# A change to a kernel

A Trainium2 kernel in raw Bass. Each change is traced through the code before it is run; then its result is given, and at the end why.

## The inputs

From the reference program:

~~~python
D_MODEL = 1024
BATCH = 1
SEQ = 256
DEPTH = 2
D_MIX = D_MODEL
GROUP_W = D_MIX // 4
MLA_HEADS = 4
MLA_NOPE = 64
MLA_ROPE = 32
MLA_V = GROUP_W // MLA_HEADS
MLA_Q_LORA = 192
MLA_KV_LORA = 128
ML_HEADS = 4
ML_DH = GROUP_W // ML_HEADS
ML_CHUNK = 64
SC_CH = GROUP_W
SC_WIDTH = 3
DF_HEADS = 4
DF_V = GROUP_W // DF_HEADS
DF_DK = DF_V // 2
Q_BLOCK = 128
ROPE_THETA = 10000.0
N_EXPERTS = 16
N_GROUPS = 4
E_PER_GROUP = N_EXPERTS // N_GROUPS
TOPK_GROUPS = 1
TOP_K = 2
D_EXPERT = 256
DN_ALPHA = (2 * DEPTH) ** 0.25
DN_BETA = (8 * DEPTH) ** -0.25
LN_EPS = 1e-5
RMS_EPS = 1e-6
IN_SIZES = (
    MLA_Q_LORA, MLA_KV_LORA, MLA_ROPE,
    GROUP_W, GROUP_W, GROUP_W, ML_HEADS, ML_HEADS, GROUP_W,
    SC_CH, SC_CH, SC_CH,
    2 * DF_HEADS * DF_DK, 2 * DF_HEADS * DF_DK, DF_HEADS * DF_V,
)
IN_COLS = sum(IN_SIZES)
kernel_name = "hybrid_mla_mlstm_conv_diffattn_grouped_moe"
_drawn_inputs = setup_inputs
def setup_inputs(seed: int = 0) -> dict:
    key = jax.random.key(seed)
    ks = iter(jax.random.split(key, 32))
    f32 = jnp.float32
    L = DEPTH
    def nrm(shape, scale):
        return jax.random.normal(next(ks), shape, f32) * scale
    def gain(shape):
        return 1.0 + nrm(shape, 0.02)
    return {
        "x": nrm((BATCH, SEQ, D_MODEL), 1.0),
        "c": nrm((BATCH, D_MODEL), 1.0),
        "w_ada": nrm((L, D_MODEL, 6 * D_MODEL), 0.5 * D_MODEL ** -0.5),
        "b_ada": nrm((L, 6 * D_MODEL), 0.02),
        "w_in": nrm((L, D_MODEL, IN_COLS), D_MODEL ** -0.5),
        "mla_g_q": gain((L, MLA_Q_LORA)),
        "mla_g_kv": gain((L, MLA_KV_LORA)),
        "mla_w_uq": nrm((L, MLA_Q_LORA, MLA_HEADS * (MLA_NOPE + MLA_ROPE)), MLA_Q_LORA ** -0.5),
        "mla_w_ukv": nrm((L, MLA_KV_LORA, MLA_HEADS * (MLA_NOPE + MLA_V)), MLA_KV_LORA ** -0.5),
        "ml_b_i": nrm((L, ML_HEADS), 0.1),
        "ml_b_f": jnp.linspace(3.0, 6.0, ML_HEADS, dtype=f32)[None, :] + nrm((L, ML_HEADS), 0.1),
        "sc_w": nrm((L, SC_WIDTH, SC_CH), SC_WIDTH ** -0.5),
        "df_lq1": nrm((L, DF_DK), 0.1),
        "df_lk1": nrm((L, DF_DK), 0.1),
        "df_lq2": nrm((L, DF_DK), 0.1),
        "df_lk2": nrm((L, DF_DK), 0.1),
        "df_g": gain((L, DF_V)),
        "w_out": nrm((L, D_MIX, D_MODEL), DN_BETA * D_MIX ** -0.5),
        "ln1_g": gain((L, D_MODEL)),
        "ln1_b": nrm((L, D_MODEL), 0.02),
        "w_router": nrm((D_MODEL, N_EXPERTS), D_MODEL ** -0.5),
        "b_router": nrm((N_EXPERTS,), 0.01),
        "w1": nrm((L, N_EXPERTS, D_MODEL, D_EXPERT), D_MODEL ** -0.5),
        "w3": nrm((L, N_EXPERTS, D_MODEL, D_EXPERT), D_MODEL ** -0.5),
        "w2": nrm((L, N_EXPERTS, D_EXPERT, D_MODEL), DN_BETA * D_EXPERT ** -0.5),
        "ln2_g": gain((L, D_MODEL)),
        "ln2_b": nrm((L, D_MODEL), 0.02),
    }
def setup_inputs(seed=0):
    import zlib
    import numpy as np
    out = dict(_drawn_inputs(seed))
    spreads = {}
    factors = {'mla_g_q': 8.0,
     'mla_g_kv': 8.0,
     'mla_w_uq': 2.813,
     'ml_b_i': 3.382,
     'df_lq1': 5.457,
     'df_lk1': 4.554,
     'df_lq2': 8.0,
     'df_lk2': 6.02,
     'df_g': 8.0}
    for name, (base, spread) in spreads.items():
        noise = np.random.default_rng([zlib.crc32(name.encode()), seed]).standard_normal(out[name].shape)
        drawn = base * np.exp(spread * noise) if base else spread * noise
        out[name] = __import__('jax').numpy.asarray(drawn.astype(out[name].dtype))
    for name, factor in factors.items():
        out[name] = (out[name] * factor).astype(out[name].dtype)
    return out
~~~

## The kernel

This version passes the check below. Parts that the changes do not touch are left out, as marked.

~~~python
import math
from collections import namedtuple
from contextlib import ExitStack
import concourse.bass as bass
import numpy as np
from concourse import mybir
F32 = mybir.dt.float32
F32R = mybir.dt.float32r
BF16 = mybir.dt.bfloat16
I32 = mybir.dt.int32
ENG = mybir.EngineType
ALU = mybir.AluOpType
# ... lines 13 to 15 left out
D = 1024
S = 256
NT = S // P
KC = D // P
DEPTH = 2
# ... lines 21 to 24 left out
DK = 32
GW = 256
N_EXP, N_GRP = 16, 4
MOD_W = 32
F_EXP = 256
# ... lines 30 to 33 left out
W_IN_TILES = [(0, 256, "a"), (256, 96, "a2"), (2152, 256, "dq"), (2408, 256, "dk"), (2664, 256, "dv"),
              (1120, 264, "gates_o"), (864, 256, "mv"), (352, 256, "mq"), (608, 256, "mk"),
              (1384, 256, "cb"), (1640, 256, "cc"), (1896, 256, "ch")]
NW_IN = len(W_IN_TILES)
W_WIDTH = 264
W_HI = 3
# ... lines 40 to 46 stand in the diff
E_DOWN = (8, 9)
N_CHUNKS = 2 * N_EXP
E_WORDS = KC * F_EXP
ADA_W = 1024
# ... lines 51 to 68 stand in the diff
C_GQ, C_GKV, C_DFG, C_L, C_BI, C_BF, C_SC = 0, 192, 320, 384, 512, 513, 514
N_CUR = 520
K_COS, K_SIN, K_PRIO, K_LI = 0, 2 * ROPE, 4 * ROPE, 4 * ROPE + N_EXP
K_IOTA = K_LI + 2 * DEPTH
# ... lines 73 to 75 left out
MOE_SEMS = ("up_first silu_done h_ready h_turned ht_out yg_hi yg_lo turned_back from_act from_dve "
# ... lines 77 to 103 left out
def build(nc, a, out):
    ctx = ExitStack()
    with ctx:
# ... lines 107 to 110 left out
        bank = [ctx.enter_context(nc.psum_tensor(f"bank{i}", [P, 512], F32)) for i in range(8)]
# ... lines 112 to 132 left out
        gate_row = at("gate_row", [P, 2, D], gate_at)
# ... lines 134 to 150 left out
        ada_open = ada_ring + [at(f"ada_open{i}", [P, ADA_W], slots_at + 4 * slot_bytes + 4 * ADA_W * i)
                               for i in range(ADA_OPEN - ADA_SLOTS)]
        assert 4 * ADA_W * (ADA_OPEN - ADA_SLOTS) <= 3 * slot_bytes
        mod_acc = sb("mod_acc", [P, ADA_COLS])
# ... lines 155 to 165 left out
        c_col = sb("c_col", [P, KC])
# ... lines 167 to 214 left out
        ones = ident_mask[:, P:2 * P]
# ... lines 216 to 242 left out
        acc_zero = sem("acc_zero")
        acc_bias = sem("acc_bias")
        acc_bias_rest = sem("acc_bias_rest")
# ... lines 246 to 248 left out
        chunk_done, down_done = sem("chunk_done"), sem("down_done")
        ada_in_sem = [sem(f"ada_loaded{i}") for i in range(ADA_OPEN)]
        ada_free = sem("ada_free")
# ... lines 252 to 258 left out
        acc_first = sem("acc_first")
        acc_rest = sem("acc_rest")
        acc_last = sem("acc_last")
        mod_cols = sem("mod_cols")
        mcol_ready = sem("mcol_ready")
        var_ready = sem("var_ready")
# ... lines 265 to 273 left out
        z_out = sem("z_out")
# ... lines 275 to 290 left out
        qk_ready = sem("qk_ready")
        qk_t = sem("qk_t")
        qT_out = sem("qT_out")
        kT_out = sem("kT_out")
        lam_dots = sem("lam_dots")
        lam_exp = sem("lam_exp")
        rows_g = sem("rows_g")
        rows_g_out = sem("rows_g_out")
        cols2 = sem("cols2")
        s_done = sem("s_done")
        max_ready = sem("max_ready")
        p_act = sem("p_act")
        p_dve = sem("p_dve")
# ... lines 304 to 308 left out
        y_ready = sem("y_ready")
# ... lines 310 to 323 left out
        to_slot_ready = sem("to_slot_ready")
        sorted_done = sem("sorted_done")
# ... lines 326 to 338 stand in the diff
            "xn_hi_ready": 2, "xn_lo_ready": 2, "to_slot_ready": 1, "sorted_done": 8, "us_hi_out": 8,
            "us_diff": 8, "us_lo_out": 8, "gates_ready": 1, "e_hi_ready": N_CHUNKS, "e_lo_ready": N_CHUNKS, "chunk_done": N_CHUNKS,
            "down_done": N_EXP, "w_free": W_TILES,
        }
        def layer_view(l):
            def nth(of, n):
                return of, l * per_layer[of.name] + n
            return nth
# ... lines 347 to 351 left out
        for l in range(DEPTH):
            loads = [(("w", l, n), w_slot(l, n), 16) for n in range(W_TILES)]
            loads += [(("up", l, c), E_RAW[c % len(E_RAW)], 32) for c in range(N_CHUNKS)]
            loads += [(("down", l, e), E_DOWN[e % 2], 16) for e in range(N_EXP)]
            for what, slot, amount in loads:
                in_slot[slot] += amount
                arrivals[what] = slot_in[slot], in_slot[slot]
# ... lines 359 to 361 left out
        def _(sp):
            sp.dma_start(c_col[:], a["c"].rearrange("b (p k) -> (b p) k", k=KC)).then_inc(c_in, 16)
# ... lines 364 to 372 stand in the diff
                    slot, before = w_slot(l, n), layer_view(l - 1)
                    if slot in E_RAW:
                        sp.wait_ge(*before(chunk_done, max(c for c in range(N_CHUNKS) if E_RAW[c % len(E_RAW)] == slot) + 1))
                    else:
                        sp.wait_ge(*(before(down_done, N_EXP - 1) if slot == E_DOWN[0] else before(moe_done, 2 * NT)))
                elif n < NW_IN and n >= len(W_RAW[l]):
                    sp.wait_ge(*Y(w_free, n - len(W_RAW[l]) + 1))
                elif n >= NW_IN:
                    sp.wait_ge(*Y(w_free, max(q for q in range(NW_IN) if w_slot(l, n) in (w_slot(l, q), w_high(l, q))) + 1))
                if n < NW_IN:
                    c0, width, _ = W_IN_TILES[n]
                    src = a["w_in"].rearrange("l (p k) n -> l p k n", k=KC)[l, :, :, c0:c0 + width]
                else:
                    width = D // W_OUT_TILES
                    c0 = (n - NW_IN) * width
                    src = a["w_out"].rearrange("l (k p) n -> l p k n", p=P)[l, :, :, c0:c0 + width]
                sp.dma_start(w_ring[w_slot(l, n)][:, :, 0:width], src).then_inc(slot_in[w_slot(l, n)], 16)
# ... lines 390 to 396 stand in the diff
            sp.dma_start(b_rt[:], a["b_router"].unsqueeze(0).to_broadcast([P, N_EXP])).then_inc(const_in, 16)
            def load_up(l, c):
                Y = layer_view(l)
                slot, e, h = E_RAW[c % len(E_RAW)], c // 2, c % 2
                if c >= len(E_RAW):
                    sp.wait_ge(*Y(chunk_done, c - len(E_RAW) + 1))
                dst = e_ring[slot][:].rearrange("p (q k f) -> p q k f", q=2, f=F_EXP)
                for q, name in enumerate(("w1", "w3")):
                    sp.dma_start(dst[:, q, :, :], a[name].rearrange("l e (p k) f -> l e p k f", k=KC)[
                        l, e, :, h * KC // 2:(h + 1) * KC // 2, :]).then_inc(slot_in[slot], 16)
            def load_down(l, e):
                if e >= 2:
                    sp.wait_ge(*layer_view(l)(down_done, e - 1))
# ... lines 410 to 420 stand in the diff
                    load_w(l, 0)
# ... lines 422 to 446 stand in the diff
        @block.gpsimd
        def _(pool):
            nc.gpsimd.memset(mod_acc[:, 0:2 * D], 0.0).then_inc(acc_zero, 1)
            nc.gpsimd.memset(mod_acc[:, 2 * D:], 0.0).then_inc(acc_zero, 1)
# ... lines 451 to 457 left out
            def root(n, cols):
                pool.wait_ge(*Y(var_ready, n))
# ... lines 460 to 465 left out
                entry_root(t + 1, t)
# ... lines 467 to 485 stand in the diff
                        entry_root(NT * (l + 1) + (t + 1), t)
        @block.scalar
        def _(act):
            act.wait_ge(acc_zero, 1)
            act.dma_start(mod_acc[0:1, 0:2 * D], a["b_ada"][0:1, 0:2 * D]).then_inc(acc_bias, 16)
            act.wait_ge(c_in, 16)
            nc.scalar.activation(c_col[:], c_col[:], ACT.Silu).then_inc(c_ready, 1)
            act.wait_ge(acc_zero, 2)
            act.dma_start(mod_acc[0:1, 2 * D:], a["b_ada"][0:1, 2 * D:]).then_inc(acc_bias_rest, 16)
            def high_part(l, n):
                Y = layer_view(l)
                act.wait_ge(*arrivals["w", l, n])
                slot = w_high(l, n)
                if n >= W_HI:
                    act.wait_ge(*Y(z_done, 2 * (n - W_HI) + 2))
                elif l > 0:
                    last = max(c for c in range(N_CHUNKS) if E_HIGH[c % len(E_HIGH)] == slot)
# ... lines 503 to 506 left out
            def up_high(l, c):
                Y = layer_view(l)
                act.wait_ge(*arrivals["up", l, c])
                slot = E_HIGH[c % len(E_HIGH)]
# ... lines 511 to 515 left out
            def evict_x(first_bank, cols):
                for t in range(NT):
                    for k in range(KC if t == 0 and cols == 1 else KC // 2):
                        act.wait_ge(*Y(xt_done, (cols * NT + t) * KC + 4 * (k // 4) + 4))
                        act.wait_ge(*Y(mcol_ready, cols + 1))
                        c0 = (k % 4) * P
                        for dst in ((u_raw, u_hi) if cols == 0 else (uT,)):
                            ins = nc.scalar.activation(dst[:, k, t * P:(t + 1) * P],
                                                       bank[first_bank + 2 * t + k // 4][:, c0:c0 + P], ACT.Identity,
                                                       bias=mcol[:, cols, 0, k:k + 1], scale=mcol[:, cols, 1, k:k + 1])
                        ins.then_inc(ut_act, 1)
            for l in range(DEPTH):
                Y, M = layer_view(l), moe_sems[l]
                high_part(l, 0)
# ... lines 530 to 535 stand in the diff
                    param(cur[:, c0:c0 + n], a[name][l:l + 1, :].to_broadcast([P, n]))
# ... lines 537 to 539 left out
                for q, name in enumerate(("df_lq1", "df_lk1", "df_lq2", "df_lk2")):
# ... lines 541 to 577 left out
                for n, (_, width, kind) in enumerate(W_IN_TILES):
# ... lines 579 to 596 left out
                    if n == 11:
# ... lines 598 to 603 stand in the diff
                nc.scalar.activation(nr_em[:, 1, :, :], bank[3][:, 8:16].rearrange("p (t h) -> p t h", t=NT), ACT.Exp,
                                     scale=-1.0)
                nc.scalar.activation(nr_em[:, 0, :, :], bank[3][:, 0:8].rearrange("p (t h) -> p t h", t=NT), ACT.Copy,
                                     scale=-1.0).then_inc(rows_out, 1)
                for t in range(NT):
# ... lines 609 to 622 stand in the diff
                        act.wait_ge(*Y(max_ready, m + 1))
# ... lines 624 to 627 left out
                        nc.scalar.activation(prob[:, m % 3, P:384], src[:, P:384], ACT.Exp, bias=nmax[:, m, 1:2],
                                             accum_out=ssum[:, m, 1:2]).then_inc(p_act, 1)
                    else:
# ... lines 631 to 634 left out
                        if h >= 2:
                            act.wait_ge(*Y(p_dve, h - 1))
# ... lines 637 to 639 left out
                for n, (b, c0) in enumerate(((4, 0), (5, 6), (6, 2))):
# ... lines 641 to 650 stand in the diff
                    act.wait_ge(*Y(xn_ready, t + 1))
                    nc.scalar.activation(xn_hi[:, t, :], xn[:, t, :], ACT.Copy).then_inc(xn_hi_ready, 1)
# ... lines 653 to 657 left out
                ln_load(1, "ln2_b")
# ... lines 659 to 672 stand in the diff
                    if step:
                        act.wait_ge(M.h_ready, step)
                    nc.scalar.activation(silu[:], bank[b][:, 0:F_EXP], ACT.Silu).then_inc(M.silu_done, 1)
# ... lines 676 to 681 stand in the diff
                        for half in range(2):
                            nc.scalar.activation(yg_hi[:, half * 512:(half + 1) * 512], bank[6 + half][:, :],
                                                 ACT.Copy).then_inc(M.yg_hi, 1)
                    for e in range(N_EXP):
                        act.wait_ge(*Y(chunk_done, 2 * e + 2))
                        silu_out(e, 0 if e == 0 else 4)
                        if e == 0:
                            act.wait_ge(M.turned_back, 1)
                            nc.scalar.activation(from_slot[:, 0, :], bank[6][:, :], ACT.Copy).then_inc(M.from_act, 1)
                        if 2 * e + 3 < N_CHUNKS:
# ... lines 692 to 697 stand in the diff
                    group_out(N_GRP - 1)
                with act.If(crowded > 0):
                    for e in range(N_EXP):
                        act.wait_ge(M.up_first, e + 1)
                        silu_out(2 * e, 4)
                        turned_out(2 * e)
                        act.wait_ge(*Y(chunk_done, 2 * e + 2))
# ... lines 705 to 710 stand in the diff
                if l > DEPTH - 2:
                    for t in range(NT):
                        act.wait_ge(*Y(x_done, t + 1))
                        act.dma_start(out[0, t * P:(t + 1) * P, :], x_sb[:, t, :]).then_inc(out_done, 16)
# ... lines 715 to 731 stand in the diff
# ... lines 732 to 742 left out
            def evict_x(first_bank, cols, t):
                for k in range(KC // 2, KC):
                    dve.wait_ge(*Y(xt_done, (cols * NT + t + 1) * KC))
                    c0 = (k % 4) * P
# ... lines 747 to 769 left out
            def post_norm(t, gate, half_done, nth, ln_wait):
                for half in range(2):
                    half_done(t, half)
                    part = slice(half * 512, (half + 1) * 512)
# ... lines 774 to 801 left out
            def up_low(l, c):
                dve.wait_ge(*layer_view(l)(e_hi_ready, c + 1))
                slot = E_RAW[c % len(E_RAW)]
                V.tensor_tensor(e_lo[slot][:], e_ring[slot][:], e_hi[E_HIGH[c % len(E_HIGH)]][:].bitcast(F32),
                                ALU.subtract).then_inc(e_lo_ready, 1)
            for l in range(DEPTH):
                Y, M = layer_view(l), moe_sems[l]
                if l < 1:
# ... lines 810 to 818 stand in the diff
                    w_low(l, 1)
                dve.wait_ge(*Y(mod_cols, 1))
# ... lines 821 to 824 left out
                for t in range(NT):
                    evict_x(0, 0, t)
                    dve.wait_ge(*Y(ut_act, (t + 1) * KC // 2))
# ... lines 828 to 852 stand in the diff
                    for q, (c0, n) in enumerate(((0, Q_LORA), (Q_LORA, KV_LORA))):
                        z = zA[:, t, c0:c0 + n]
                        c1 = (2 * t + q) * Q_LORA
                        ins = V.tensor_tensor_reduce(out=t1[:, c1:c1 + n], in0=z, in1=z, scale=1.0 / n,
                                                     scalar=RMS_EPS, op0=ALU.mult, op1=ALU.add, accum_out=var[:, 2 * t + q:2 * t + q + 1])
                ins.then_inc(var_ready, 1)
                dve.wait_ge(*Y(var_ready, 1))
# ... lines 860 to 875 left out
                for q in range(2):
                    c0 = C_L + 2 * q * DK
# ... lines 878 to 914 left out
# ... lines 915 to 923 stand in the diff
                link(V.tensor_tensor(cuT[:, :, 2:S + 2], ccT, chT, ALU.mult))
                y = conv_y
                dve.wait_ge(*Y(qk_ready, 1))
# ... lines 927 to 1000 left out
                for m in range(NMAP + 2):
# ... lines 1002 to 1025 left out
                    if m == 12 + 2:
                        diff_out(1)
# ... lines 1028 to 1049 stand in the diff
                    V.tensor_tensor(xn_lo[:, t, :], xn[:, t, :], xn_hi[:, t, :].bitcast(F32), ALU.subtract).then_inc(xn_lo_ready, 1)
# ... lines 1051 to 1074 left out
                gst, get = gs.rearrange("p (t g) -> p t g", t=NT), ge.rearrange("p (t g) -> p t g", t=NT)
# ... lines 1076 to 1080 left out
                over, fits = rt[:, 251:252], rt[:, 252:253]
# ... lines 1082 to 1154 left out
                with dve.If(crowded < 1):
                    def group_out(g):
                        for half in range(2):
                            dve.wait_ge(M.yg_hi, 2 * g + half + 1)
                            part = slice(half * 512, (half + 1) * 512)
# ... lines 1160 to 1163 left out
                    for e in range(N_EXP):
                        hidden(e, gates_s[:, e:e + 1], 0 if e == 0 else 4)
                        if e == 0:
                            dve.wait_ge(M.turned_back, 2)
                            V.tensor_copy(from_slot[:, 1, :], bank[7][:, :]).then_inc(M.from_dve, 1)
                        if 2 * e + 3 < N_CHUNKS:
                            up_low(l, 2 * e + 3)
                        if e % 4 == 0 and e > 0:
# ... lines 1172 to 1178 stand in the diff
                    dve.wait_ge(*Y(gates_ready, 1))
                    for e in range(N_EXP):
                        for t in range(NT):
                            hidden(2 * e + t, gates[:, t, e:e + 1], 4)
                        if 2 * e + 3 < N_CHUNKS:
# ... lines 1184 to 1190 stand in the diff
                    post_norm(t, 1, lambda t, half: dve.wait_ge(*Y(moe_done, 2 * t + half + 1)), 7 + t,
                              lambda: dve.wait_ge(ln_in, 64 * l + 64)).then_inc(x_done, 1)
                    if l < DEPTH - 1:
# ... lines 1194 to 1200 left out
        def _(pe):
# ... lines 1202 to 1209 left out
            def mod_col(b, section, j):
                for k in range(KC):
                    cols = mod_acc[:, section * D + k:section * D + k + KC * (P - 1) + 1:KC]
                    c0 = (j * KC + k) * MOD_W
# ... lines 1214 to 1219 left out
            def turn_x(first_bank, t):
                for k in range(KC):
                    c0 = (k % 4) * P
                    pe.transpose(bank[first_bank + 2 * t + k // 4][:, c0:c0 + P], xn[:, t, k:k + KC * (P - 1) + 1:KC],
                                 ident).then_inc(xt_done, 1)
            def w_step(l, n, half):
# ... lines 1226 to 1228 left out
                hi, lo = w_hi[w_high(l, n)], w_lo[w_slot(l, n)]
# ... lines 1230 to 1237 left out
                for k in range(KC):
                    for q, (u, wt) in enumerate(((u_hi, hi), (u_hi, lo), (u_lo, hi))):
                        first, final = k == 0 and q == 0, k == KC - 1 and q == 2
# ... lines 1241 to 1296 left out
            def turn_qk():
                pe.wait_ge(*Y(qk_ready, 1))
# ... lines 1299 to 1301 left out
                for q, src in enumerate((qf, kf)):
                    for t in range(NT):
                        dst = bank[2 + t if q == 0 else t]
# ... lines 1305 to 1317 stand in the diff
            def scores(m):
                if m < 4:
                    q, k = qfT[:, m, :], kfT[:, m, :]
                    dst = bank[m % 4]
                    if m == 0:
                        pe.wait_ge(*Y(qT_out, 2))
                        pe.wait_ge(*Y(kT_out, 2))
# ... lines 1325 to 1360 left out
            def values(m):
                pe.wait_ge(*Y(pt_out, m + 1))
                pT = probT[:, m % 2, :]
                if m < 4:
                    v_ = [kvn[:, t, m * 2 * DV:(m + 1) * 2 * DV] for t in range(NT)]
                    at_col = m * 2 * DV
                elif m < 12:
                    j = m - 4
                    pair, q = divmod(j, 4)
                    v_ = [zD[:, t, 512 + pair * 2 * DV:512 + (pair + 1) * 2 * DV] for t in range(NT)]
                    at_col = q * 2 * DV - (DV if q >= 2 else 0)
                    if j == 0:
                        pe.wait_ge(*Y(y_ready, 1))
                    if j == 4:
                        pe.wait_ge(*Y(o_read, NT))
                else:
                    h = m - 12
                    v_ = [m_v[:, t, (h // 2) * 2 * DV:(h // 2 + 1) * 2 * DV] for t in range(NT)]
                    at_col = h * 2 * DV - (DV if h % 2 else 0)
                    if h == 0:
                        pe.wait_ge(*Y(o_read, 2 * NT))
                dst = [bank[6 + t][:, at_col:at_col + 2 * DV] for t in range(NT)]
                pe.matmul(dst[0], pT[:, 0:P], v_[0], start=True, stop=True)
                pe.matmul(dst[1], pT[:, P:S], v_[0], start=True, stop=False)
                pe.matmul(dst[1], pT[:, S:384], v_[1], start=False, stop=True).then_inc(pv_done, 1)
# ... lines 1386 to 1435 left out
            def sort_tokens():
                pe.wait_ge(*Y(xn_hi_ready, NT))
# ... lines 1438 to 1445 stand in the diff
                                           start=(q == 0 and t == 0), stop=(q == 1 and t == NT - 1))
                    mm.then_inc(sorted_done, 1)
            def expert_up(l, e, tile, b, step, first, done):
                if step > 1:
                    pe.wait_ge(M.h_ready, step)
# ... lines 1451 to 1455 left out
                for h in range(2):
                    c = 2 * e + h
                    hi, lo = [w[:].rearrange("p (q k f) -> p q k f", q=2, f=F_EXP)
# ... lines 1459 to 1518 left out
            for l in range(DEPTH):
                Y, M = layer_view(l), moe_sems[l]
# ... lines 1521 to 1539 left out
                        turn_rows()
# ... lines 1541 to 1547 stand in the diff
                    if 2 <= m < NMAP + 2:
                        turn_probs(m - 2)
                    if m >= 3:
                        values(m - 3)
# ... lines 1552 to 1556 left out
                for t in range(NT):
                    pe.wait_ge(*Y(xn_ready, t + 1))
                    turn_x(4, t)
                    if t == 0:
# ... lines 1561 to 1567 stand in the diff
                crowded = nc.values_load(path[0:1, 0:1], engines=[ENG.PE], min_val=0, max_val=1)
                with pe.If(crowded < 1):
# ... lines 1570 to 1573 left out
                    turn_hidden(0)
                    for e in range(1, N_EXP):
                        if e > 1:
                            expert_up(l, e, e // 4, 4, e, True, True)
                        g, j = divmod(e - 1, 4)
                        if j == 0:
                            if g > 0:
                                pe.wait_ge(M.yg_hi, 2 * g)
                                pe.wait_ge(M.yg_lo, 2 * g)
                            else:
                                pe.wait_ge(M.from_act, 1)
                                pe.wait_ge(M.from_dve, 1)
# ... lines 1586 to 1591 stand in the diff
                with pe.If(crowded > 0):
                    for e in range(N_EXP):
                        for t in range(NT):
                            step = 2 * e + t
                            if step:
                                pe.wait_ge(M.h_ready, step)
                            expert_up(l, e, t, 4, step, t == 0, t == 1)
                            if step:
# ... lines 1600 to 1605 stand in the diff
_INS = ["x", "c", "w_ada", "b_ada", "w_in", "mla_g_q", "mla_g_kv", "mla_w_uq", "mla_w_ukv", "ml_b_i", "ml_b_f",
# ... lines 1607 to 1621 left out
~~~

## The check

Each version is built for the chip and then run in the instruction-level simulator with its race detector on. The run must end, and the outputs must be finite and agree with the reference within bounds. A version can fail by a data race, a semaphore race, a deadlock, NaN or inf, wrong values, a read of memory that it has not written, or a refusal by the build. The simulator fills memory that was never written with NaN and refuses most reads of bytes that still belong to an earlier tile. The race detector takes semaphore waits and drains, with what follows from them, as order. Queue order serves between TensorE's matmuls and transposes, except in the row-tile case below; on another engine it does not order a compute instruction's write after an earlier compute instruction's read, whatever the distance. It also counts as data races, when nothing orders them, two engines on one PSUM bank and 32-partition quadrant, reads included; two matmuls from different row tiles of one tiling mode into one bank and quadrant; and two Pool instructions in which different Q7 cores both read or both write the same 16 partitions, the cores being counted from each operand's start partition. A wait on an engine's compute instruction covers its earlier compute instructions. Most reads of SBUF or PSUM bytes last written under another tensor's name are refused, padding included.

## Change 1, to the kernel above

~~~diff
--- before.py
+++ after.py
@@ -40,7 +40,7 @@
 W_OUT_TILES = 4
 W_TILES = NW_IN + W_OUT_TILES
 N_SLOTS = 10
-W_RAW = ((0, 1, 2, 3), (6, 7, 3, 8, 4, 5, 9))
+W_RAW = ((0, 1, 2, 3), (6, 7, 3, 8, 9))
 W_HIGH = ((7, 8, 9), (2, 0, 1))
 E_RAW = (4, 5, 6, 7, 3)
 E_HIGH = (0, 1, 2)
@@ -51,18 +51,37 @@
 ADA_SLOTS = 3
 ADA_OPEN = 9
 ADA_COLS = 6 * D
-ADA_TILES = KC * ADA_COLS // ADA_W
-ADA_FIRST = KC * 2 * D // ADA_W
-ADA_BETWEEN = {n: range(2 * (n - 1), 2 * n if n < NW_IN - 1 else ADA_TILES - ADA_FIRST) for n in range(1, NW_IN)}
-ADA_REST = [(k, m) for k in range(KC) for m in (2, 3, 4)] + [(k, 5) for k in range(KC)]
-ADA_INNER = 3 * KC
-OPEN_ROUNDS = -(-ADA_TILES // ADA_OPEN)
-assert DEPTH == 2 and ADA_TILES % ADA_OPEN == ADA_SLOTS
-ADA_NEXT = [(k, m) for k in range(KC) for m in (0, 1, 2)] + [(k, m) for k in range(KC) for m in (3, 4, 5)]
-ADA_EARLY = 3 * KC
-ADA_STEP = 3
-ADA_AHEAD = 2
-ADA_STEPS = ADA_TILES // ADA_STEP
+ADA_EARLY = 8
+ADA_REUSED = 4
+def ada_tiles():
+    tiles = [(0, k, m, None) for k in range(KC) for m in (0, 1)]
+    begin = {"first": 0}
+    def add(name, more):
+        begin[name] = len(tiles)
+        tiles.extend(more)
+    nxt = [(1, k, m, ADA_SLOTS) for k in range(KC) for m in (0, 1)]
+    for l in range(DEPTH):
+        add(("rest", l), [(l, k, m, ADA_OPEN if l == 0 else ADA_SLOTS + ADA_REUSED) for k in range(KC) for m in (2, 3, 4)])
+        if l == 0:
+            add("next", nxt[:ADA_EARLY])
+        add(("last", l), [(l, k, 5, ADA_SLOTS) for k in range(KC)])
+        if l == 0:
+            add("next_late", nxt[ADA_EARLY:])
+    where, loads, newest, newest_section = [], [0] * ADA_OPEN, [None] * ADA_OPEN, {}
+    start = 0
+    for i, (l, k, m, ring) in enumerate(tiles):
+        ring = ring or ADA_OPEN
+        if i in begin.values() and i > 0 and ring != previous:
+            start = i
+        buf = (i - start) % ring
+        loads[buf] += 1
+        where.append((l, k, m, buf, loads[buf], newest[buf], newest_section.get((l, m))))
+        newest[buf], newest_section[l, m] = i, i
+        previous = ring
+    return where, begin
+ADA, ADA_AT = ada_tiles()
+ADA_FIRST, ADA_REST = 2 * KC, 3 * KC
+ADA_BETWEEN = {n: range(2 * (n - 1), 2 * n if n < NW_IN - 1 else ADA_REST) for n in range(1, NW_IN)}
 COUNTS = 64
 CAP = P
 N_ARENA = 11080
@@ -326,13 +345,13 @@
         us_hi_out, us_diff, us_lo_out = sem("us_hi_out"), sem("us_diff"), sem("us_lo_out")
         moe_sems = [MoeSems(*[sem(f"{name}_{n}") for name in MOE_SEMS]) for n in range(DEPTH)]
         per_layer = {
-            "scalar_chain": 1, "acc_first": 1, "acc_rest": 1, "acc_last": 1, "mod_cols": 1, "mcol_ready": 2, "var_ready": 8,
+            "scalar_chain": 1, "acc_first": 1, "acc_rest": 1, "acc_last": 1, "rows_g": 6, "rows_g_out": 6, "mod_cols": 1, "mcol_ready": 2, "var_ready": 8,
             "rstd_ready": 8, "xn_ready": 2, "xt_done": 32, "ut_act": 20, "ut_dve": 12, "hi_ready": 12,
             "lo_ready": 12, "u_split": 2, "z_done": 24, "z_out": 24, "lat_ready": 1, "lat_t": 2, "lat_act": 1,
             "lat_dve": 1, "gate_t": 1, "f_ready": 1, "lf_ready": 1, "rows_ready": 1, "rows_t": 1,
             "rows_out": 1, "proj_done": 4, "q_out": 2, "kv_out": 2, "d_roped": 1, "d_t": 2, "d_out": 2,
-            "qk_ready": 1, "qk_t": 4, "qT_out": 2, "kT_out": 2, "lam_dots": 1, "lam_exp": 1, "rows_g": 4,
-            "rows_g_out": 4, "cols2": 1, "s_done": 16, "max_ready": 12, "p_act": 12, "p_dve": 4,
+            "qk_ready": 1, "qk_t": 4, "qT_out": 2, "kT_out": 2, "lam_dots": 1, "lam_exp": 1,
+            "cols2": 1, "s_done": 16, "max_ready": 12, "p_act": 12, "p_dve": 4,
             "decay_ready": 4, "pt_done": 16, "pt_out": 16, "pv_done": 16, "o_read": 4, "y_ready": 3, "y_t": 3,
             "y_out_act": 3, "conv_ready": 1, "mix_done": 8, "ln1_used": 1, "logits": 2, "score_ready": 1,
             "moe_done": 4, "x_done": 2, "group_ready": 1, "ranks": 1, "path_ready": 1,
@@ -364,9 +383,13 @@
             sp.dma_start(x_sb[:], a["x"].rearrange("b (t p) d -> (b p) t d", p=P)).then_inc(x_in, 16)
             sp.dma_start(ident_mask[:], a["ident_mask"]).then_inc(ident_in, 16)
             ada = a["w_ada"].rearrange("l (p k) n -> l k p n", k=KC)
-            def load_ada(l, k, m, slot, nth):
-                sp.wait_ge(ada_free, nth + 1)
-                sp.dma_start(ada_open[slot][:], ada[l, k, :, m * ADA_W:(m + 1) * ADA_W]).then_inc(ada_in_sem[slot], 16)
+            def load_ada(i):
+                l, k, m, buf, _, before, _ = ADA[i]
+                if before is not None:
+                    sp.wait_ge(ada_free, before + 1)
+                if l > 0 and buf >= ADA_SLOTS:
+                    sp.wait_ge(*layer_view(l - 1)(chunk_done, N_CHUNKS))
+                sp.dma_start(ada_open[buf][:], ada[l, k, :, m * ADA_W:(m + 1) * ADA_W]).then_inc(ada_in_sem[buf], 16)
             def load_w(l, n):
                 Y = layer_view(l)
                 if l > 0 and n < len(W_RAW[l]):
@@ -390,7 +413,7 @@
             for n in range(ADA_FIRST):
                 if n == ADA_FIRST - 3:
                     load_w(0, 0)
-                load_ada(0, n // 2, n % 2, n % ADA_OPEN, n)
+                load_ada(n)
             sp.dma_start(const[:], a["const"]).then_inc(const_in, 16)
             sp.dma_start(head_sel[:], a["head_sel"]).then_inc(const_in, 16)
             sp.dma_start(w_rt[:], a["w_router"].rearrange("(p k) n -> p k n", k=KC)).then_inc(const_in, 16)
@@ -410,11 +433,6 @@
                 slot = E_DOWN[e % 2]
                 sp.dma_start(e_ring[slot][:].rearrange("p (c n) -> p c n", c=2),
                              a["w2"].rearrange("l e (c p) n -> l e p c n", p=P)[l, e]).then_inc(slot_in[slot], 16)
-            def load_next_ada(l, step):
-                if l < DEPTH - 1 and step < ADA_STEPS:
-                    for i in range(ADA_STEP * step, ADA_STEP * (step + 1)):
-                        k, m = ADA_NEXT[i]
-                        load_ada(l + 1, k, m, i % ADA_SLOTS, (l + 1) * ADA_TILES + ADA_OPEN - ADA_SLOTS + i)
             for l in range(DEPTH):
                 Y = layer_view(l)
                 if l > 0:
@@ -422,25 +440,27 @@
                 for n in range(1, W_TILES):
                     load_w(l, n)
                     if n in ADA_BETWEEN:
-                        if l < 1:
-                            for q in ADA_BETWEEN[n]:
-                                load_ada(0, *ADA_REST[q], (ADA_FIRST + q) % ADA_OPEN, ADA_FIRST + q)
-                if l == 0:
-                    sp.wait_ge(ada_free, ADA_OPEN + ADA_TILES)
+                        for q in ADA_BETWEEN[n]:
+                            load_ada(ADA_AT["rest", l] + q)
+                sp.wait_ge(ada_free, ADA_AT["rest", l] + ADA_REST)
                 sp.wait_ge(*Y(w_free, NW_IN))
                 for c in range(len(E_RAW) - 1):
                     load_up(l, c)
                 for e in range(2):
                     load_down(l, e)
-                for step in range(ADA_AHEAD):
-                    load_next_ada(l, step)
+                if l < DEPTH - 1:
+                    for i in range(ADA_EARLY):
+                        load_ada(ADA_AT["next"] + i)
                 sp.wait_ge(*Y(mix_done, 2 * W_OUT_TILES))
                 load_up(l, len(E_RAW) - 1)
                 for e in range(N_EXP):
                     for c in (2 * e + 5, 2 * e + 6):
                         if c < N_CHUNKS:
                             load_up(l, c)
-                    load_next_ada(l, ADA_AHEAD + e)
+                    if e < KC:
+                        load_ada(ADA_AT["last", l] + e)
+                    elif l < DEPTH - 1:
+                        load_ada(ADA_AT["next_late"] + e - KC)
                     if 2 <= e + 1 < N_EXP:
                         load_down(l, e + 1)
             sp.wait_ge(out_done, 16 * NT)
@@ -467,19 +487,18 @@
             for l in range(DEPTH):
                 Y, M = layer_view(l), moe_sems[l]
                 root(1, slice(0, 4))
+                if l < DEPTH - 1:
+                    pool.wait_ge(*Y(mcol_ready, 1))
+                    nc.gpsimd.memset(mod_acc[:, 0:2 * D], 0.0).then_inc(acc_zero, 1)
                 root(2, slice(0, 8))
-                if l < DEPTH - 1:
-                    pool.wait_ge(*Y(rows_g_out, 2))
-                    pool.wait_ge(*Y(y_ready, 3))
-                    nc.gpsimd.memset(mod_acc[:, 0:3 * D], 0.0).then_inc(acc_zero, 1)
                 for t in range(NT):
                     root(3 + 2 * t, slice(t, t + 1))
                     root(4 + 2 * t, slice(t, t + 1))
                 if l < DEPTH - 1:
                     pool.wait_ge(*Y(cols2, 1))
-                    pool.wait_ge(*Y(rows_g, 4))
-                    pool.wait_ge(*Y(to_slot_ready, 1))
-                    nc.gpsimd.memset(mod_acc[:, 3 * D:6 * D], 0.0).then_inc(acc_zero, 1)
+                    pool.wait_ge(*Y(rows_g, 6))
+                    pool.wait_ge(*Y(chunk_done, N_CHUNKS - 2))
+                    nc.gpsimd.memset(mod_acc[:, 2 * D:], 0.0).then_inc(acc_zero, 1)
                 for t in range(NT):
                     root(7 + t, slice(t, t + 1))
                     if l < DEPTH - 1:
@@ -530,6 +549,9 @@
                 high_part(l, 1)
                 evict_x(0, 0)
                 high_part(l, 2)
+                if l > 0:
+                    act.wait_ge(acc_zero, 2 * l + 2)
+                    act.dma_start(mod_acc[0:1, 2 * D:], a["b_ada"][l:l + 1, 2 * D:]).then_inc(acc_bias_rest, 16)
                 def param(dst, src):
                     act.dma_start(dst, src).then_inc(small_in, 16)
                 def row_param(c0, name, n):
@@ -598,6 +620,9 @@
                         d_out_all()
                 ln_load(0, "ln1_g")
                 ln_load(1, "ln1_b")
+                if l < DEPTH - 1:
+                    act.wait_ge(acc_zero, 2 * l + 3)
+                    act.dma_start(mod_acc[0:1, 0:2 * D], a["b_ada"][l + 1:l + 2, 0:2 * D]).then_inc(acc_bias, 16)
                 act.wait_ge(*Y(lam_dots, 1))
                 nc.scalar.activation(lam[:, 2:4], lam[:, 0:2], ACT.Exp).then_inc(lam_exp, 1)
                 act.wait_ge(*Y(rows_t, 1))
@@ -609,14 +634,12 @@
                     act.wait_ge(*Y(qk_t, t + 1))
                     nc.scalar.activation(qfT[:, :, t * P:(t + 1) * P],
                                          bank[2 + t][0:QK, :].rearrange("p (h s) -> p h s", h=NH), ACT.Copy).then_inc(qT_out, 1)
-                def gate_out(g):
-                    for half in range(2):
-                        act.wait_ge(*Y(rows_g, 2 * g + half + 1))
-                        nc.scalar.activation(gate_row[:, g, half * 512:(half + 1) * 512], bank[4 + half][:, :],
-                                             ACT.Copy).then_inc(rows_g_out, 1)
                 for m in range(NMAP):
                     if m == 2:
-                        gate_out(0)
+                        for half in range(2):
+                            act.wait_ge(*Y(rows_g, half + 1))
+                            nc.scalar.activation(gate_row[:, 0, half * 512:(half + 1) * 512], bank[4 + half][:, :],
+                                                 ACT.Copy).then_inc(rows_g_out, 1)
                     act.wait_ge(*Y(s_done, m + 1))
                     if m < 12:
                         src = bank[m % 4]
@@ -641,10 +664,6 @@
                     act.wait_ge(*Y(y_t, n + 1))
                     nc.scalar.activation(uT[:, c0:c0 + 2, :], bank[b][:, :].rearrange("p (c s) -> p c s", c=2),
                                          ACT.Copy).then_inc(y_out_act, 1)
-                if l < DEPTH - 1:
-                    after = l + 1
-                    act.wait_ge(acc_zero, 2 * l + 3)
-                    act.dma_start(mod_acc[0:1, 0:3 * D], a["b_ada"][after:after + 1, 0:3 * D]).then_inc(acc_bias, 16)
                 for c in range(len(E_HIGH)):
                     up_high(l, c)
                 def norm_high(t):
@@ -659,14 +678,10 @@
                 act.wait_ge(*Y(logits, NT))
                 nc.scalar.activation(score[:], bank[0][:, 0:NT * N_EXP].rearrange("p (t e) -> p t e", t=NT),
                                      ACT.Sigmoid).then_inc(score_ready, 1)
-                gate_out(1)
                 for k in range(KC):
                     act.wait_ge(*Y(sorted_done, k + 1))
                     nc.scalar.activation(us_hi[:, k, :], bank[k][:, :], ACT.Identity, bias=mcol[:, 1, 0, k:k + 1],
                                          scale=mcol[:, 1, 1, k:k + 1]).then_inc(us_hi_out, 1)
-                if l < DEPTH - 1:
-                    act.wait_ge(acc_zero, 2 * l + 4)
-                    act.dma_start(mod_acc[0:1, 3 * D:6 * D], a["b_ada"][after:after + 1, 3 * D:6 * D]).then_inc(acc_bias, 16)
                 act.wait_ge(*Y(path_ready, 1))
                 crowded = nc.values_load(path[0:1, 0:1], engines=[ENG.Activation], min_val=0, max_val=1)
                 def silu_out(step, b):
@@ -676,6 +691,12 @@
                 def turned_out(step):
                     act.wait_ge(M.h_turned, step + 1)
                     nc.scalar.activation(hT[:], bank[5][:, 0:F_EXP], ACT.Copy).then_inc(M.ht_out, 1)
+                def gate_out(e):
+                    q = e - KC - 2
+                    if 0 <= q < 4:
+                        act.wait_ge(*Y(rows_g, q + 3))
+                        nc.scalar.activation(gate_row[:, 1, q * 256:(q + 1) * 256], bank[5][:, 256:512],
+                                             ACT.Copy).then_inc(rows_g_out, 1)
                 with act.If(crowded < 1):
                     def group_out(g):
                         act.wait_ge(*Y(down_done, 4 * g + 4))
@@ -692,6 +713,7 @@
                             up_high(l, 2 * e + 3)
                         if e % 4 == 0 and e > 0:
                             group_out(e // 4 - 1)
+                        gate_out(e)
                         turned_out(e)
                         if 2 * e + 4 < N_CHUNKS:
                             up_high(l, 2 * e + 4)
@@ -705,6 +727,7 @@
                         silu_out(2 * e + 1, 4)
                         if 2 * e + 3 < N_CHUNKS:
                             up_high(l, 2 * e + 3)
+                        gate_out(e)
                         turned_out(2 * e + 1)
                         if 2 * e + 4 < N_CHUNKS:
                             up_high(l, 2 * e + 4)
@@ -715,17 +738,19 @@
             act.wait_ge(out_done, 16 * NT)
         @block.vector
         def _(dve):
-            nc.vector.sem_inc(ada_free, ADA_OPEN)
             V = nc.vector
             chain = [0]
             def link(ins):
                 chain[0] += 1
                 ins.then_inc(v, 1)
                 dve.wait_ge(v, chain[0])
-            def ada_step(slot, slot_round, k_col, m):
-                dve.wait_ge(ada_in_sem[slot], 16 * slot_round)
+            def ada_step(i):
+                l, k, m, buf, nth, _, before = ADA[i]
+                dve.wait_ge(ada_in_sem[buf], 16 * nth)
+                if before is not None:
+                    dve.wait_ge(ada_free, before + 1)
                 part = mod_acc[:, m * ADA_W:(m + 1) * ADA_W]
-                V.scalar_tensor_tensor(out=part, in0=ada_open[slot][:], scalar=k_col, in1=part,
+                V.scalar_tensor_tensor(out=part, in0=ada_open[buf][:], scalar=c_col[:, k:k + 1], in1=part,
                                        op0=ALU.mult, op1=ALU.add).then_inc(ada_free, 1)
             dve.wait_ge(ident_in, 16)
             V.tensor_copy(im_bf[:], ident_mask[:]).then_inc(im_ready, 1)
@@ -810,9 +835,7 @@
                     dve.wait_ge(c_ready, 1)
                     dve.wait_ge(acc_bias, 16)
                     for n in range(ADA_FIRST):
-                        if n >= 2:
-                            dve.wait_ge(ada_free, ADA_OPEN + n - 1)
-                        ada_step(n % ADA_OPEN, n // ADA_OPEN + 1, c_col[:, n // 2:n // 2 + 1], n % 2)
+                        ada_step(n)
                 if l == 0:
                     dve.drain().then_inc(acc_first, 1)
                     w_low(l, 0)
@@ -828,25 +851,16 @@
                     dve.wait_ge(*Y(ut_dve, (t + 1) * KC // 2))
                     low_part(t)
                 def ada_rest(lo, hi):
-                    if l < 1:
-                        if lo == 0:
-                            dve.wait_ge(acc_bias_rest, 16)
-                        for q in range(lo, hi):
-                            n = ADA_FIRST + q
-                            back = 3 if q < ADA_INNER else 1
-                            if q >= 3:
-                                dve.wait_ge(ada_free, ADA_OPEN + n - back + 1)
-                            k, m = ADA_REST[q]
-                            ada_step(n % ADA_OPEN, n // ADA_OPEN + 1, c_col[:, k:k + 1], m)
+                    if lo == 0:
+                        dve.wait_ge(acc_bias_rest, 16 * (l + 1))
+                    for q in range(lo, hi):
+                        ada_step(ADA_AT["rest", l] + q)
                 if l > 0:
                     w_low(l, 1)
                 w_low(l, 2)
                 ada_rest(0, 4)
                 w_low(l, 3)
                 ada_rest(4, 6)
-                if l > 0:
-                    dve.drain().then_inc(acc_rest, 1)
-                    nc.vector.sem_inc(acc_last, 1)
                 dve.wait_ge(small_in, 16 * 14 * (l + 1))
                 dve.wait_ge(*Y(z_out, 4))
                 for t in range(NT):
@@ -915,9 +929,8 @@
                 qpe = qf[:, :, :].rearrange("p t (h c) -> p t h c", h=NH)[:, :, :, NOPE:QK]
                 dve.wait_ge(*Y(d_roped, 1))
                 rotate(qpe, qpe, NH).then_inc(qk_ready, 1)
-                ada_rest(23, ADA_INNER)
-                if l < 1:
-                    dve.drain().then_inc(acc_rest, 1)
+                ada_rest(23, ADA_REST)
+                dve.drain().then_inc(acc_rest, 1)
                 dve.wait_ge(*Y(z_out, 24))
                 dve.wait_ge(*Y(z_done, 24))
                 V.memset(cuT[:, :, 0:2], 0.0)
@@ -1028,22 +1041,17 @@
                         diff_y()
                 dve.wait_ge(*Y(p_dve, NH))
                 mlstm_y()
-                if l < 1:
-                    ada_rest(ADA_INNER, ADA_TILES - ADA_FIRST)
-                    dve.drain().then_inc(acc_last, 1)
-                def next_ada(step):
-                    if l < DEPTH - 1 and step < ADA_STEPS:
-                        base = ADA_OPEN + (l + 1) * ADA_TILES
-                        for i in range(ADA_STEP * step, ADA_STEP * (step + 1)):
-                            k, m = ADA_NEXT[i]
-                            if i == 0:
-                                dve.wait_ge(acc_bias, 32)
-                            if i == ADA_EARLY:
-                                dve.wait_ge(acc_bias, 48)
-                            dve.wait_ge(ada_free, base + max(0, i - 2))
-                            ada_step(i % ADA_SLOTS, OPEN_ROUNDS + i // ADA_SLOTS + 1, c_col[:, k:k + 1], m)
-                for step in range(ADA_AHEAD):
-                    next_ada(step)
+                if l < DEPTH - 1:
+                    dve.wait_ge(acc_bias, 16 * (l + 2))
+                    for i in range(ADA_EARLY):
+                        ada_step(ADA_AT["next"] + i)
+                def ada_beside(e):
+                    if e < KC:
+                        ada_step(ADA_AT["last", l] + e)
+                        if e == KC - 1:
+                            dve.drain().then_inc(acc_last, 1)
+                    elif l < DEPTH - 1:
+                        ada_step(ADA_AT["next_late"] + e - KC)
                 def norm_low(t):
                     dve.wait_ge(*Y(xn_hi_ready, t + 1))
                     dve.wait_ge(*Y(xt_done, (NT + t + 1) * KC))
@@ -1172,7 +1180,7 @@
                             group_out(e // 4 - 1)
                         if 2 * e + 4 < N_CHUNKS:
                             up_low(l, 2 * e + 4)
-                        next_ada(ADA_AHEAD + e)
+                        ada_beside(e)
                     group_out(N_GRP - 1)
                 with dve.If(crowded > 0):
                     nc.vector.sem_inc(v, 1)
@@ -1184,7 +1192,7 @@
                             up_low(l, 2 * e + 3)
                         if 2 * e + 4 < N_CHUNKS:
                             up_low(l, 2 * e + 4)
-                        next_ada(ADA_AHEAD + e)
+                        ada_beside(e)
                 if l < DEPTH - 1:
                     dve.drain().then_inc(acc_first, 1)
                 for t in range(NT):
@@ -1305,13 +1313,22 @@
                         for h in range(NH):
                             mm = pe.transpose(dst[0:QK, h * P:(h + 1) * P], src[:, t, h * QK:(h + 1) * QK], ident)
                         mm.then_inc(qk_t, 1)
-            def gate_rows(section):
-                pe.wait_ge(*(Y(acc_rest, 1) if section == 2 else Y(acc_last, 1)))
+            def gate_rows():
+                pe.wait_ge(*Y(acc_rest, 1))
+                pe.wait_ge(*Y(z_out, 24))
                 for half in range(2):
-                    pe.wait_ge(*Y(z_out, 24))
-                    c0 = section * D + half * 512
+                    c0 = 2 * D + half * 512
                     pe.matmul(bank[4 + half][:, :], ones, mod_acc[:, c0:c0 + 512], start=True,
                               stop=True).then_inc(rows_g, 1)
+            def gate_rows_2(e):
+                q = e - KC - 2
+                if 0 <= q < 4:
+                    if q == 0:
+                        pe.wait_ge(*Y(acc_last, 1))
+                    else:
+                        pe.wait_ge(*Y(rows_g_out, q + 2))
+                    c0 = 5 * D + q * 256
+                    pe.matmul(bank[5][:, 256:512], ones, mod_acc[:, c0:c0 + 256], start=True, stop=True).then_inc(rows_g, 1)
             def columns_2():
                 mod_col(7, 3, 0)
                 mod_col(7, 4, 1).then_inc(cols2, 1)
@@ -1438,8 +1455,6 @@
                 pe.wait_ge(*Y(xn_lo_ready, NT))
                 pe.wait_ge(*Y(to_slot_ready, 1))
                 for k in range(KC):
-                    if k == 4:
-                        pe.wait_ge(*Y(rows_g_out, 4))
                     for q, part in enumerate((xn_hi, xn_lo)):
                         for t in range(NT):
                             mm = pe.matmul(bank[k][:, :], part[:, t, k:k + KC * (P - 1) + 1:KC], to_slot_r[:, t, :],
@@ -1541,7 +1556,7 @@
                 pe.wait_ge(*Y(z_out, 21))
                 turn_qk()
                 keep_warm(bank[4][:, :], 10)
-                gate_rows(2)
+                gate_rows()
                 for m in range(NMAP + 3):
                     if m < NMAP:
                         scores(m).then_inc(s_done, 1)
@@ -1561,7 +1576,6 @@
                         columns_2()
                 for t in range(NT):
                     router(t).then_inc(logits, 1)
-                gate_rows(5)
                 count_tokens()
                 sort_tokens()
                 pe.wait_ge(*Y(path_ready, 1))
@@ -1586,6 +1600,7 @@
                         expert_down(l, e - 1, e - 1, (6, 7), j == 0, j == 3, down_done)
                         if g > 0 and j == 0:
                             scatter(g - 1)
+                        gate_rows_2(e)
                         turn_hidden(e)
                     expert_down(l, N_EXP - 1, N_EXP - 1, (6, 7), False, True, down_done)
                     scatter(N_GRP - 1)
@@ -1600,6 +1615,8 @@
                                 q, r = divmod(step - 1, 2)
                                 expert_down(l, q, step - 1, (2 * r, 2 * r + 1), q == 0, q == N_EXP - 1,
                                             moe_done if q == N_EXP - 1 else down_done if r == 1 else None)
+                            if t == 1:
+                                gate_rows_2(e)
                             turn_hidden(step)
                     expert_down(l, N_EXP - 1, 2 * N_EXP - 1, (2, 3), False, True, moe_done)
                     nc.tensor.sem_inc(down_done, 1)
~~~

### Trace

1. Hunks in order.
- `W_RAW[1]` loses slots 4 and 5.
- A table `ADA` replaces the old tile lists: it gives layer, k, section, buffer, load count and two predecessor indices.
- `per_layer`: `rows_g` and `rows_g_out` go from 4 to 6.
- SP: `load_ada(i)`, new load places, and a wait on `ada_free` per layer.
- Pool: the memsets of `mod_acc` become 0:2D after `mcol_ready`, and 2D: after `cols2`, `rows_g` 6 and `chunk_done` 30.
- ACT: the bias DMAs move; `gate_out(e)` reads `bank[5][:, 256:512]` in four quarters inside the expert loop.
- DVE: `ada_step(i)` by table; the starting `sem_inc(ada_free, ADA_OPEN)` goes; `ada_beside(e)` runs in the expert loop with `acc_last`.
- PE: `gate_rows()` keeps section 2; `gate_rows_2(e)` writes `bank[5][:, 256:512]`; the `rows_g_out` wait in `sort_tokens` goes.

2. The table by hand. Begins: first 0, rest0 16, next 40, last0 48, next_late 56, rest1 64, last1 88, 96 tiles in all. The ring is 9 for 0..39 with start 0, 3 for 40..63 with start 40, 7 for 64..87, 3 for 88..95. Tile 40 has buffer 0, before 36. Tile 43 has buffer 0, before 40. Tile 64 has buffer 0, before 61. Tile 67 has buffer 3, before 39. DVE consumes 0..15, 16..39, 40..47, 48..55, 56..63, 64..87, 88..95, which is the table order, so `ada_free >= before + 1` really means that tile `before` is finished. The dropped `sem_inc` of 9 fits, since first loads have `before` None and every other count lost its offset.

3. Do buffers 3..6 in layer 1 collide with slots 4 and 5? They take 16384 bytes from `slots_at + 4 * slot_bytes`; the assert requires `slot_bytes` of at least 8192, so two slots hold them. Earlier readers are layer 0's up chunks, and `sp.wait_ge(*layer_view(l - 1)(chunk_done, N_CHUNKS))` covers them. Layer 1's own up loads come after `ada_free` reaches 64 + 24 = 88. Each DMA fills the whole buffer under the name that DVE reads. `W_RAW[1]` no longer names 4 or 5, which settles the weights. The body of `w_slot` is left out.

4. Is layer 0's earlier start of expert loads safe? The wait falls from 57 (after `mlstm_y`) to 40 (after `ada_rest(23, ADA_REST)`). The 24 rest tiles are the last users of buffers 3..8, and `w_free` 12 frees slots 7, 8 and 9 from the input weights' high parts. Later ada tiles of layer 0 use buffers 0..2 only. Nothing collides in the printed lines.

5. Memsets and biases. `acc_zero`: 2 at the start, 3 after the 0:2D memset of layer 0, 4 after the 2D: one. ACT waits for 3 before the next layer's 0:2D bias and for 4 (2*1+2) before layer 1's rest bias. The 0:2D memset follows `mcol_ready`, which follows PE's column reads. The 2D: memset follows `cols2` and all six `rows_g`; the last of those follow `acc_last`, and so DVE's writes to section 5. DVE waits `acc_bias` 32 before tile 40 and `acc_bias_rest` 32 before tile 64. These orders hold.

6. Can SP and DVE lock in the expert loop? At e = 0 SP loads chunks 5 and 6 (`chunk_done` 1 and 2), then tile 48 with before 45, already consumed. At e = 3 tile 51 needs `ada_free` 49, i.e. DVE's step e = 0. At e = 15 tile 63 needs tile 60, consumed at e = 12. The tile of step e needs DVE only up to e - 3, and `load_down(e + 1)` follows it. No cycle appears.

7. Bank 5. `gate_rows_2(e)` acts for e = 10..13, q = 0..3. At e = 10 the PE order is `expert_down(l, e - 1, ...)`, `gate_rows_2(e)`, `turn_hidden(e)`. The ACT order is `silu_out(10, 4)`, `up_high(l, 23)`, `gate_out(10)`, `turned_out(10)`. Is the gate matmul ordered after ACT's read of bank 5 in `turned_out(9)`? `expert_down` of expert 9 consumes the `hT` written by that activation, so its wait, in the omitted body, must stand on `ht_out`. That direction is plausible.

8. The other direction: is PE's `turn_hidden(10)` ordered after `gate_out(10)` has read bank 5? The matmul ends in `.then_inc(rows_g, 1)`; ACT does `act.wait_ge(*Y(rows_g, q + 3))` and then reads `bank[5][:, 256:512]`. PE goes straight on to `turn_hidden(10)`, whose result ACT reads as `bank[5][:, 0:F_EXP]` after `h_turned`. So PE writes columns 0..255 of bank 5 while ACT may be reading columns 256..511, over the same partitions.

9. Could a wait inside the omitted `turn_hidden` close this? It must be one that ACT or a successor signals after `gate_out(10)`. The read's own signal is `rows_g_out`; its next printed consumer on PE is `pe.wait_ge(*Y(rows_g_out, q + 2))` at e = 11, after `turn_hidden(10)`. ACT's next signal is `ht_out` from `turned_out(10)`, which itself waits for `h_turned` 11 and therefore for `turn_hidden(10)`; waiting on that would lock. `silu_done`, and so DVE's `h_ready` for step 10, comes from `silu_out`, before `gate_out` on ACT. `turn_hidden` is untouched by the diff and served when no gate read lay there. No edge exists.

10. Do different columns save it? The Trainium skill's PSUM page says a collision goes by bank and 32-partition quadrant, with disjoint columns of one bank colliding as well, and asks for semaphores by bank. Both accesses span all four quadrants. The check counts the pair as a data race.

11. The crowded branch has the same shape: with `t == 1`, `gate_rows_2(e)` precedes `turn_hidden(step)`, and ACT calls `gate_out(e)` before `turned_out(2 * e + 1)`. Either branch therefore exposes the pair.

12. Remaining places. Without the `rows_g_out` wait, `sort_tokens` writes banks 4 and 5 long after the section-2 eviction at m = 2; bank users between are in omitted lines. `rows_g` totals 2 + 4 = 6. The final gate quarter is evicted at e = 13, before ACT's later `ht_out` that leads to `moe_done`, so `post_norm` sees it.

13. Weighing: table, buffers, memsets and counts hold. The unordered ACT read of bank 5 against PE's next transpose into that bank is present on every schedule, first at e = 10 of layer 0 and repeated at e = 11..13. The forecast is a data race as a PSUM bank conflict.

Verdict before the run: it fails with a data race (chance of passing: 5 in 100).

### Result

The version failed with a data race.

~~~text
PsumBankConflict: PSUM bank conflict (core 0): PE WRITE(bank5) and the earlier Activation READ(bank5) both use PSUM bank 5, partitions 0-31, and nothing orders them: the earlier instruction is Activation instruction #199 and engine PE is only synchronized with Activation instructions through #197.
Prior Instruction I-1157 : ACT Activation wait:S[rows_g]>=3 out=[dt.float32@gate_row_113_set+1024:[[2048, 128], [1, 256]]] in=[dt.float32@bank5_set+256:[[512, 128], [1, 256]], 0, 1, 0] func=ActivationFunctionType.Copy  update:S[rows_g_out]++1
Current Instruction I-5974 :  PE Matmult wait:S[h_ready_0]>=11 out=[dt.float32@bank5_set:[[512, 128], [1, 128]]] in=[dt.float32@ident_mask_set:[[256, 128], [1, 128]], dt.float32@hid_123_set:[[256, 128], [1, 128]]] start_tensor_calc=True stop_tensor_calc=True is_transpose=True tile_size=(128, 128) tile_position=(0, 0) 
~~~

## Trying a fix

Steps 8 and 9 found this pair. Activation #199 (I-1157, `rows_g` at least 3, bank5 at +256) is the q = 0 read in `gate_out(10)`; PE's I-5974, waiting `h_ready_0` at 11, is a transpose of `turn_hidden(10)`, with PE synchronized only through #197.

~~~diff
--- before.py
+++ after.py
@@ -1330,4 +1330,5 @@
                     c0 = 5 * D + q * 256
                     pe.matmul(bank[5][:, 256:512], ones, mod_acc[:, c0:c0 + 256], start=True, stop=True).then_inc(rows_g, 1)
+                    pe.wait_ge(*Y(rows_g_out, q + 3))
             def columns_2():
                 mod_col(7, 3, 0)
~~~

Section 2 gives `rows_g_out` 2, so q + 3 counts exactly the quarter just read, and both branches go through this helper before their transpose. The new risk is a lock. ACT reaches `gate_out(e)` before `turned_out`, after work that needs only PE instructions already issued, `down_done` 12 at e = 12 included, so no cycle appears. Left-out waits in `up_high` and a second, hidden fault remain possible. Chance of passing: 87 in 100.

The patched version passed the check.

The pass confirms that this wait closes the pair without a lock in the branches that the check ran, though the patched version was not run on a chip. Nothing printed shows the crowded branch being run. The patch cures the fault. It gives up the overlap of each quarter's read with PE's next transpose, and makes the older wait at q + 2 redundant. The left-out waits in `up_high`, named as a risk, caused no fault.

## Why change 1 failed

The deciding rule is the Trainium skill's, on its PSUM page, and the check's too: two engines on one bank and quadrant need ordering, whatever the columns. Before the change section 5 was evicted ahead of the expert loop, and `sort_tokens` waited for `rows_g_out` at 4, so no gate read met a transpose in bank 5. A chip would be harmed if the accesses overlap: the page reports `PSUM_COLLISION` and mostly wrong read data, even at disjoint columns.

The trace in hindsight. Steps 8 and 9 decided it, and both hold. Step 7 rested on a guess about the left-out body of `expert_down`; the patched version keeps that order of calls and passes, so the simulator finds the gate matmul ordered after ACT's previous `hT` read. Step 9 rested partly on the left-out body of `turn_hidden`, which the failing run settles. Step 12 left the users of banks 4 and 5 open; the patched version passes without the old wait in `sort_tokens`, in both layers. Step 11's crowded branch is not what the failing run took in layer 0: a wait for `h_ready_0` at 11 fits e = 10 of the other branch, as the crowded one would need 22.

To carry over. When a change puts a second result in unused columns of a PSUM bank that another engine evicts, check that the writing engine's next write anywhere in that bank, in the quadrants that the eviction reads, is ordered after the eviction, not only its next write to the same columns.
